# A change to a kernel

A Trainium2 kernel in Tile. Each change is traced through the code before it is run; then its result is given, and at the end why.

## The inputs

From the reference program:

~~~python
D_MODEL = 1024
BATCH = 1
SEQ = 512
DEPTH = 1
DEC_BATCH = 1
DEC_SEQ = 1024
PAST_LEN = 128
HEAD_DIM = 64
N_HEADS_DIL = 8
DIL_WIDTH = N_HEADS_DIL * HEAD_DIM
N_HEADS_GLA = 4
GLA_DK = 64
GLA_DV = 128
GLA_KEY_WIDTH = N_HEADS_GLA * GLA_DK
GLA_WIDTH = N_HEADS_GLA * GLA_DV
GLA_RANK = 16
GLA_TAU = 16.0
GLA_CHUNK = 64
DILATED_PATTERNS = ((128, 1), (512, 4), (2048, 16))
ROT_DIM = HEAD_DIM // 4
ROPE_THETA = 500000.0
D_FF = ((8 * D_MODEL // 3 + 255) // 256) * 256
EPS = 1e-6
NEG_INF = -1e30
PROJ_SPLITS = (DIL_WIDTH, DIL_WIDTH, DIL_WIDTH, GLA_KEY_WIDTH, GLA_KEY_WIDTH, GLA_WIDTH, GLA_WIDTH, 2 * GLA_RANK)
PROJ_WIDTH = sum(PROJ_SPLITS)
PROJ_OFFSETS = tuple(int(o) for o in np.cumsum(PROJ_SPLITS)[:-1])
kernel_name = "hybrid_gla_dilated_encoder"
_drawn_inputs = setup_inputs
def setup_inputs(seed: int = 0) -> dict:
    key = jax.random.key(seed)
    ks = jax.random.split(key, 16)
    f32 = jnp.float32
    nrm = lambda k, shape, scale: jax.random.normal(k, shape, f32) * scale
    gain = lambda k, n: jnp.ones((DEPTH, n), f32) + nrm(k, (DEPTH, n), 0.02)
    return {
        "x_prompt": nrm(ks[0], (BATCH, SEQ, D_MODEL), 1.0),
        "x_sample": nrm(ks[1], (DEC_BATCH, DEC_SEQ, D_MODEL), 1.0),
        "g_mix": gain(ks[2], D_MODEL),
        "w_in": nrm(ks[3], (DEPTH, D_MODEL, PROJ_WIDTH), D_MODEL ** -0.5),
        "w_gate_f": nrm(ks[4], (DEPTH, GLA_RANK, GLA_KEY_WIDTH), GLA_RANK ** -0.5),
        "b_gate_f": nrm(ks[5], (DEPTH, GLA_KEY_WIDTH), 0.1),
        "w_gate_b": nrm(ks[6], (DEPTH, GLA_RANK, GLA_KEY_WIDTH), GLA_RANK ** -0.5),
        "b_gate_b": nrm(ks[7], (DEPTH, GLA_KEY_WIDTH), 0.1),
        "g_gla": gain(ks[8], GLA_DV),
        "w_out": nrm(ks[9], (DEPTH, D_MODEL, D_MODEL), D_MODEL ** -0.5),
        "g_ffn": gain(ks[10], D_MODEL),
        "w_ffn_gate": nrm(ks[11], (DEPTH, D_MODEL, D_FF), D_MODEL ** -0.5),
        "w_ffn_up": nrm(ks[12], (DEPTH, D_MODEL, D_FF), D_MODEL ** -0.5),
        "w_ffn_down": nrm(ks[13], (DEPTH, D_FF, D_MODEL), D_FF ** -0.5),
        "g_final": jnp.ones((D_MODEL,), f32) + nrm(ks[14], (D_MODEL,), 0.02),
    }
def setup_inputs(seed=0):
    import zlib
    import numpy as np
    out = dict(_drawn_inputs(seed))
    spreads = {}
    factors = {'g_mix': 3.054,
     'b_gate_f': 3.951,
     'b_gate_b': 4.172,
     'g_gla': 6.339,
     'g_ffn': 4.206,
     'g_final': 2.873}
    for name, (base, spread) in spreads.items():
        noise = np.random.default_rng([zlib.crc32(name.encode()), seed]).standard_normal(out[name].shape)
        drawn = base * np.exp(spread * noise) if base else spread * noise
        out[name] = __import__('jax').numpy.asarray(drawn.astype(out[name].dtype))
    for name, factor in factors.items():
        out[name] = (out[name] * factor).astype(out[name].dtype)
    return out
~~~

## The kernel

This version passes the check below. Parts that the changes do not touch are left out, as marked.

~~~python
from contextlib import ExitStack
from collections import deque
import numpy as np
import concourse.bass as bass
from concourse import mybir
from concourse.masks import make_identity
F32 = mybir.dt.float32
R32 = mybir.dt.float32r
I32 = mybir.dt.int32
AF = mybir.ActivationFunctionType
ALU = mybir.AluOpType
D = 1024
EPS = 1e-6
SEQS = [(0, 1024), (1024, 512)]
PSUM = bass.MemoryType.PSUM
def f32(ap):
    return ap.bitcast(F32)
def pa_phase(tc, x, w_in, g_mix, w_z, b_z, g_gla, c_bias, c_rope, c_tri, c_msk, catT, bcs, ident):
    nc = tc.nc
    st = ExitStack()
    E = st.enter_context
    sr = ExitStack()
    ER = sr.enter_context
    cst = E(tc.tile_pool(name="pa_c", bufs=1))
    hp = ER(tc.tile_pool(name="pa_h", bufs=8, side="right"))
    wp = ER(tc.tile_pool(name="pa_w", bufs=11, side="right"))
    rp = E(tc.tile_pool(name="pa_raw", bufs=3))
    dp = ER(tc.tile_pool(name="pa_d", bufs=1, side="right"))
    gp = E(tc.tile_pool(name="pa_g", bufs=1))
    tp = E(tc.tile_pool(name="pa_t", bufs=2))
    sp = E(tc.tile_pool(name="pa_s", bufs=3))
    pp = E(tc.tile_pool(name="pa_p", bufs=2))
    sm = E(tc.tile_pool(name="pa_sm", bufs=4))
    pj = E(tc.tile_pool(name="ps_pj", bufs=2, space=PSUM))
    psc = E(tc.tile_pool(name="ps_sc", bufs=2, space=PSUM))
    ptr = E(tc.tile_pool(name="ps_tr", bufs=2, space=PSUM))
    pv_ = E(tc.tile_pool(name="ps_pv", bufs=1, space=PSUM))
    pgl = E(tc.tile_pool(name="ps_gl", bufs=1, space=PSUM))
    V, A, G, PE = nc.vector, nc.scalar, nc.gpsimd, nc.tensor
    mh = cst.tile([128, 1], F32, name="mh")
    one = cst.tile([128, 1], F32, name="one")
    gm = cst.tile([128, 8], F32, name="gm")
    gg = cst.tile([128, 1], F32, name="gg")
    bias = cst.tile([128, 1920], F32, name="bias")
    rope = cst.tile([128, 8, 32], F32, name="rope")
    msk = cst.tile([128, 128], I32, name="msk")
    tri = cst.tile([128, 258], R32, name="tri")
    bz = cst.tile([128, 512], F32, name="bz")
    wz = cst.tile([128, 512], R32, name="wz")
    rstd = cst.tile([128, 12], F32, name="rstd")
    rstd8 = cst.tile([128, 12], F32, name="rstd8")
# ... lines 52 to 54 left out
    def load_consts():
        nc.sync.dma_start(gg, g_gla)
        nc.sync.dma_start(rope, c_rope)
        nc.sync.dma_start(msk, c_msk)
        r = rp.tile([128, 512], F32, tag="raw", name="triraw")
        nc.sync.dma_start(r[:, :258], c_tri)
        A.copy(tri, r[:, :258])
        nc.sync.dma_start(bz, b_z.partition_broadcast(128))
        r = rp.tile([128, 512], F32, tag="raw", name="wzraw")
        V.memset(r, 0.0)
        for i in range(4):
            for d in range(2):
                dst = r[32 * i + 16 * d:32 * i + 16 * d + 16].rearrange("p (h d c) -> p h d c", d=2, c=64)
                nc.sync.dma_start(dst[:, :, d], w_z[d].rearrange("p (h c) -> p h c", c=64))
        A.copy(wz, r)
        V.tensor_tensor(wz[64:128], r[64:128], f32(wz)[64:128], op=ALU.subtract)
        nc.sync.dma_start(bias, c_bias)
    now = [0]
    tasks = {}
    def later(n, fn):
        tasks.setdefault(now[0] + n, []).append(fn)
    hh, hl, xin = {}, {}, {}
    def x_load(s, t):
        T = SEQS[s][0] // 128 + t
        xr = sp.tile([128, D], F32, tag="sc", name="xr")
        nc.sync.dma_start(xr, x[T * 128:(T + 1) * 128, :])
        xin[s, t] = xr
    def x_prep(s, t):
        T = SEQS[s][0] // 128 + t
        xr = xin.pop((s, t))
        h = hp.tile([128, 8, 128], R32, tag="hh", name="hh")
        l = hp.tile([128, 8, 128], R32, tag="hl", name="hl")
        hh[s, t], hl[s, t] = h, l
        for j in range(2):
            p = psc.tile([128, 4, 128], F32, tag="sc", name="pxt")
            for k in range(4):
                PE.transpose(p[:, k, :], xr[:, (4 * j + k) * 128:(4 * j + k + 1) * 128], ident)
            js = slice(4 * j, 4 * j + 4)
            A.copy(h[:, js], p)
            V.tensor_tensor(l[:, js], p, f32(h[:, js]), op=ALU.subtract)
        ss = sm.tile([128, 1], F32, tag="ss", name="ss")
        A.activation(xr, xr, AF.Square, accum_out=ss)
        ms = sm.tile([128, 1], F32, tag="ms", name="ms")
        G.tensor_scalar(ms, ss, 1.0 / D, EPS, op0=ALU.mult, op1=ALU.add)
        G.tensor_tensor(rstd[:, T:T + 1], ms, mh, op=ALU.pow)
        G.tensor_scalar(rstd8[:, T:T + 1], rstd[:, T:T + 1], 0.125, 1.0, op0=ALU.mult, op1=ALU.mult)
    W = {}
    def load_w(s, g, k):
        n = 416 if g == 0 else 384
        r = rp.tile([128, 512], F32, tag="raw", name="wraw")
        nc.sync.dma_start(r[:, :n], w_in[g][:, k, :])
        h = wp.tile([128, 416], R32, tag="wh", name="wh")
        l = wp.tile([128, 416], R32, tag="wl", name="wl")
        A.activation(h[:, :n], r[:, :n], AF.Copy, scale=gm[:, k:k + 1])
        V.scalar_tensor_tensor(l[:, :n], r[:, :n], gm[:, k:k + 1], f32(h)[:, :n], op0=ALU.mult, op1=ALU.subtract)
        W[s, g, k] = (h, l)
    hs = {}
    def gates(s, t, ps):
        t0, S = SEQS[s]
        T = t0 // 128 + t
        g = tp.tile([128, 128], F32, tag="g32", bufs=1, name="g32")
        A.activation(g.rearrange("p (a b) -> p a b", a=4), ps[:, None, 384:416].to_broadcast([128, 4, 32]),
                     AF.Copy, scale=rstd[:, T:T + 1])
        zt = pp.tile([128, 2, 512], F32, tag="pth", name="zt")
        z, m = zt[:, 0], zt[:, 1]
        at = pp.tile([128, 2, 512], R32, tag="ptl", name="lat")
        ah, al = at[:, 0], at[:, 1]
        def a():
            p = ptr.tile([128, 512], F32, tag="tr", name="ptr")
            PE.transpose(p[:, :128], g, ident)
            gs = tp.tile([128, 128], R32, tag="gs", bufs=1, name="gs")
            A.copy(gs, p[:, :128])
            for r in (32, 96):
                V.tensor_tensor(gs[r:r + 32], p[r:r + 32, :128], f32(gs)[r:r + 32], op=ALU.subtract)
            later(2, lambda: b(gs))
        def b(gs):
            p = ptr.tile([128, 512], F32, tag="tr", name="ptr")
            PE.matmul(p, lhsT=gs, rhs=wz, start=True, stop=True)
            V.tensor_tensor(z, p, bz, op=ALU.add)
            V.tensor_scalar(m, z, 0.0, None, op0=ALU.min)
            V.scalar_tensor_tensor(z, m, 2.0, z, op0=ALU.mult, op1=ALU.subtract)
            A.activation(z, z, AF.Exp)
            A.activation(z, z, AF.Ln, bias=one)
            G.tensor_tensor(z, m, z, op=ALU.subtract)
            A.copy(ah, z)
            G.tensor_tensor(al, z, f32(ah), op=ALU.subtract)
            later(6, c)
        def c():
            p = ptr.tile([128, 512], F32, tag="tr", name="ptr")
            for d in range(2):
                v4 = lambda q: q.rearrange("p (h d c) -> p h d c", d=2, c=64)[:, :, d]
                PE.matmul(v4(p), lhsT=tri[:, 128 * d:128 * d + 128], rhs=v4(ah), start=True, stop=False)
                PE.matmul(v4(p), lhsT=tri[:, 128 * d:128 * d + 128], rhs=v4(al), start=False, stop=True)
            A.copy(m, p)
            nc.sync.dma_start(bcs[t0 + t * 128:t0 + t * 128 + 128, :], m)
            p = ptr.tile([128, 512], F32, tag="tr", name="ptr")
            for h in range(4):
                for i, q in enumerate((ah, al)):
                    PE.matmul(p[:, 2 * h:2 * h + 2], lhsT=q[:, 128 * h:128 * h + 128], rhs=tri[:, 256:258],
                              start=(i == 0), stop=(i == 1))
            V.tensor_copy(hs[s][:, :, t, :], p[:, :8].rearrange("p (h c) -> p h c", c=2))
            if t == S // 128 - 1:
                n = t + 1
                r = gp.tile([128, 4, 8], F32, tag="rho", name="rho")
                V.tensor_tensor(r[:, :, :n - 1], hs[s][:, :, 0:n - 1, 1], hs[s][:, :, 1:n, 0], op=ALU.add)
                A.activation(r[:, :, :n - 1], r[:, :, :n - 1], AF.Exp)
                rho[s] = r
        later(1, a)
    rho = {}
    dil = {}
    def d_new(s, g):
        qk = dp.tile([128, 4, 1024], R32, tag="qk", name="qk")
        kl = dp.tile([128, 2, 1024], R32, tag="kl", name="kl")
        v = dp.tile([128, 8, 2, 128], R32, tag="v", name="v")
        dil[s, g] = (qk, kl, v)
    def d_evac(s, g, t, ps):
        T = SEQS[s][0] // 128 + t
        qk, kl, v = dil[s, g]
        a = tp.tile([128, 4, 2, 64], F32, tag="qk32", name="qk32")
        A.activation(a, ps[:, :256].rearrange("p (a d) -> p a d", d=64)[:, :, None, :].to_broadcast([128, 4, 2, 64]),
                     AF.Copy, scale=rstd[:, T:T + 1])
        a = a.rearrange("p a b d -> p (a b) d")
        pv3 = ps[:, 256:384].rearrange("p (h d) -> p h d", d=64)
        A.activation(v[:, t, :, 0:64], pv3, AF.Copy, scale=rstd[:, T:T + 1])
        V.scalar_tensor_tensor(v[:, t, :, 64:128], pv3, rstd[:, T:T + 1], f32(v[:, t, :, 0:64]),
                               op0=ALU.mult, op1=ALU.subtract)
        x16 = a[:, :, 0:16]
        u = tp.tile([128, 8, 16], F32, tag="ru", bufs=1, name="ru")
        w = tp.tile([128, 8, 16], F32, tag="rw", bufs=1, name="rw")
        cs = rope[:, t, :]
        R = G if s == 0 and g == 0 else V
# ... lines 186 to 189 left out
        def tr():
            p = ptr.tile([128, 4, 128], F32, tag="tr", name="ptr")
            for i in range(4):
                PE.transpose(p[:, i, :], a[:, 2 * i:2 * i + 2, :].rearrange("p a b -> p (a b)"), ident)
            sl = slice(t * 128, t * 128 + 128)
            A.copy(qk[:, :, sl], p)
            V.tensor_tensor(kl[:, :, sl], p[:, 2:4], f32(qk[:, 2:4, sl]), op=ALU.subtract)
            V.tensor_tensor(qk[64:128, 0:2, sl], p[64:128, 0:2], f32(qk[64:128, 0:2, sl]), op=ALU.subtract)
        later(4, tr)
    def attend(s, g):
        t0, S = SEQS[s]
# ... lines 201 to 203 left out
        N = len(units)
        scs, pt = {}, {}
        def sc_(j):
            h, t = units[j]
            qs = qk[:, h, t * 128:t * 128 + 128]
            sc = sp.tile([128, 1024], F32, tag="sc", name="sc")
            mx = sm.tile([128, 2], F32, tag="mx", name="mx")
            for c in range(S // 512):
                p = psc.tile([128, 512], F32, tag="sc", name="psc")
# ... lines 213 to 218 left out
            nm = sm.tile([128, 1], F32, tag="nm", name="nm")
# ... lines 220 to 223 left out
            l = sm.tile([128, 1], F32, tag="l", name="l")
            A.activation(sc[:, :S], sc[:, :S], AF.Exp, bias=nm, scale=0.125, accum_out=l)
            rl = sm.tile([128, 1], F32, tag="rl", name="rl")
# ... lines 227 to 229 left out
        def tr_(j):
            sc = scs.pop(j)
            i = j % 2
            if i == 0:
                for jj in range(n // 4):
                    pt[j // 2, jj] = (pp.tile([128, 4, 256], R32, tag="pth", name="pth"),
                                      pp.tile([128, 4, 256], R32, tag="ptl", name="ptl"))
            for jj in range(n // 4):
                p = ptr.tile([128, 4, 128], F32, tag="tr", name="ptr")
# ... lines 239 to 244 left out
        def pv(m):
            h, t = units[2 * m]
            head = 2 * (g // 2) + h
            p = pv_.tile([128, 256], F32, tag="pv", name="pv")
            for k in range(n):
                a, b = pt[m, k // 4]
                PE.matmul(p, lhsT=v[:, k, h, :], rhs=a[:, k % 4, :], start=(k == 0), stop=False)
                PE.matmul(p, lhsT=v[:, k, h, :], rhs=b[:, k % 4, :], start=False, stop=(k == n - 1))
            o = tp.tile([64, 256], F32, tag="oT", name="oT")
            A.copy(o, p[64:128])
            V.tensor_tensor(o, p[0:64], o, op=ALU.add)
            nc.sync.dma_start(catT[64 * head:64 * head + 64, t0 + 128 * t:t0 + 128 * t + 256], o)
# ... lines 257 to 265 left out
    def g_new(s, g):
        d = {}
        for nm in ("qT", "at", "v", "r", "S"):
            d[nm] = gp.tile([128, 8, 128], F32, tag="g" + nm, name="g" + nm)
        gl[s, g] = d
    e_t = {}
    def g_gate(s, g, t):
        t0 = SEQS[s][0]
        hd = g // 2
        e = tp.tile([128, 3, 2, 64], F32, tag="e", name="e")
        nc.sync.dma_start(e[:, 2], bcs[t0 + t * 128:t0 + t * 128 + 128, hd * 128:hd * 128 + 128]
                          .rearrange("t (d c) -> t d c", d=2))
        A.activation(e[:, 0], e[:, 2], AF.Exp)
        A.activation(e[:, 1], e[:, 2], AF.Exp, scale=-1.0)
        e_t[s, g, t] = e
    def g_evac(s, g, t, ps):
        t0, S = SEQS[s]
        T = t0 // 128 + t
# ... lines 284 to 287 left out
        qi = tp.tile([128, 2, 64], F32, tag="qi", name="qi")
        ki = tp.tile([128, 2, 64], F32, tag="ki", name="ki")
# ... lines 290 to 295 left out
        kT = tp.tile([128, 128], F32, tag="kT", name="kT")
        qT = d["qT"][:, t]
        def tr():
            p = ptr.tile([128, 512], F32, tag="tr", name="ptr")
            PE.transpose(p[:, 0:128], qi.rearrange("p a b -> p (a b)"), ident)
            PE.transpose(p[:, 128:256], ki.rearrange("p a b -> p (a b)"), ident)
            A.copy(qT, p[:, 0:128])
            V.tensor_copy(kT, p[:, 128:256])
            later(2, att)
        def att():
            p = pgl.tile([128, 512], F32, tag="gl", name="pgl")
            pb = ptr.tile([128, 512], F32, tag="tr", name="ptr")
# ... lines 308 to 312 left out
            u = gp.tile([128, 8, 128], F32, tag="gu", name="gu") if t == 0 else d["u"]
# ... lines 314 to 325 left out
    def g_scan(s, g):
        n = SEQS[s][1] // 128
        hd = g // 2
        d = gl[s, g]
        u, Sx = d["u"], d["S"]
        r = rho[s]
        for t in range(n - 2, -1, -1):
            G.tensor_scalar(Sx[64:128, t], u[64:128, t + 1], r[64:128, hd, t:t + 1], 1.0, op0=ALU.mult, op1=ALU.mult)
            if t > 0:
                G.tensor_tensor(u[64:128, t], u[64:128, t], Sx[64:128, t], op=ALU.add)
    def g_silu(s, g, c):
        rr = gl[s, g]["r"][:, 4 * c:4 * c + 4].rearrange("p a b -> p (a b)")
        zt = pp.tile([128, 2, 512], F32, tag="pth", name="zt")
        z, m = zt[:, 0], zt[:, 1]
        V.tensor_scalar(m, rr, 0.0, None, op0=ALU.min)
        V.scalar_tensor_tensor(z, m, 2.0, rr, op0=ALU.mult, op1=ALU.subtract)
        A.activation(z, z, AF.Exp)
        A.activation(z, z, AF.Ln, bias=one)
        V.tensor_tensor(z, m, z, op=ALU.subtract)
        A.activation(z, z, AF.Exp)
        G.tensor_tensor(rr, rr, z, op=ALU.mult)
    def g_out(s, g, t):
        t0, S = SEQS[s]
        n = S // 128
        hd = g // 2
        d = gl[s, g]
        p = psc.tile([128, 512], F32, tag="sc", name="pgo")
        PE.matmul(p[:, 0:128], lhsT=d["at"][:, t], rhs=d["v"][:, t], start=True, stop=False)
        r0 = 64 if t == 0 else 0
        r1 = 64 if t == n - 1 else 128
        PE.matmul(p[:, 0:128], lhsT=d["qT"][r0:r1, t], rhs=d["S"][r0:r1, t], start=False, stop=True)
        sq = tp.tile([128, 128], F32, tag="gsq", bufs=4, name="gsq")
        ss = sm.tile([128, 1], F32, tag="ss", name="ss")
        A.activation(sq, p[:, 0:128], AF.Square, accum_out=ss)
        ms = sm.tile([128, 1], F32, tag="ms", name="ms")
        rs = sm.tile([128, 1], F32, tag="rs", name="rs")
        G.tensor_scalar(ms, ss, 1.0 / 128, EPS, op0=ALU.mult, op1=ALU.add)
        G.tensor_tensor(rs, ms, mh, op=ALU.pow)
        V.scalar_tensor_tensor(sq, p[:, 0:128], rs, d["r"][:, t], op0=ALU.mult, op1=ALU.mult)
        def tr():
            p = ptr.tile([128, 512], F32, tag="tr", name="ptr")
            PE.transpose(p[:, 0:128], sq, ident)
            o = tp.tile([128, 128], F32, tag="goT", name="goT")
            A.activation(o, p[:, 0:128], AF.Copy, scale=gg)
            nc.sync.dma_start(catT[512 + 128 * hd:512 + 128 * hd + 128, t0 + 128 * t:t0 + 128 * t + 128], o)
        later(3, tr)
    att = [None, 0.0, 0.0]
    def att_steps():
        if att[0] is None:
            return
        att[2] += att[1]
        while att[2] >= 1.0 and att[0] is not None:
            att[2] -= 1.0
            if next(att[0], "end") == "end":
                att[0] = None
    def att_drain():
        while att[0] is not None:
            if next(att[0], "end") == "end":
                att[0] = None
    def tick():
        for fn in tasks.pop(now[0], ()):
            fn()
        att_steps()
        now[0] += 1
    steps = [(s, g) for s in range(2) for g in range(8)]
    nc.sync.dma_start(gm, g_mix)
    x_load(0, 0)
    for k in range(4):
        load_w(0, 0, k)
    x_load(0, 1)
    x_prep(0, 0)
    for k in range(4, 8):
        load_w(0, 0, k)
    load_consts()
    for si, (s, g) in enumerate(steps):
        t0, S = SEQS[s]
        n = S // 128
        cols = 416 if g == 0 else 384
        nxt = steps[si + 1] if si + 1 < len(steps) else None
        if g == 0:
            hs[s] = gp.tile([128, 4, 8, 2], F32, tag="hs", name="hs")
        if g % 2 == 0:
            d_new(s, g)
        else:
            g_new(s, g)
            g_gate(s, g, 0)
            N = 2 * n + 3
            q = 4 * n
            def start(s=s, g=g, N=N, q=q):
                att[0], att[1], att[2] = attend(s, g - 1), N / (q - 7.0), 0.0
            later(6, start)
        if g % 2 == 0 and si > 0:
            ps_, pg = steps[si - 1]
            m = SEQS[ps_][1] // 128
            later(7, lambda ps_=ps_, pg=pg: g_scan(ps_, pg))
            for c in range(m // 4 - 1, -1, -1):
                later(4, lambda ps_=ps_, pg=pg, c=c: g_silu(ps_, pg, c))
            sp_ = 3 if n == 8 and m == 8 else 2 if m == 4 else 1
            for i in range(m):
                later(9 + sp_ * i, lambda ps_=ps_, pg=pg, t=m - 1 - i: g_out(ps_, pg, t))
        for t in range(n):
            ps = pj.tile([128, 512], F32, tag="pj", name="pj")
            if s == 0 and g == 0:
                if t + 2 < n:
                    x_load(0, t + 2)
            for qd in range(4):
                for k in (2 * qd, 2 * qd + 1):
                    wh, wl = W[s, g, k]
                    a, b = hh[s, t], hl[s, t]
                    for i, (l_, r_) in enumerate(((a, wh), (a, wl), (b, wh))):
                        PE.matmul(ps[:, :cols], lhsT=l_[:, k, :], rhs=r_[:, :cols],
                                  start=(k == 0 and i == 0), stop=(k == 7 and i == 2))
                if s == 0 and g == 0 and qd == 1 and t + 1 < n:
                    x_prep(0, t + 1)
                if qd == 3:
                    if g % 2 == 0:
                        if t == 0:
# ... lines 443 to 445 left out
                        d_evac(s, g, t, ps)
                    else:
                        g_evac(s, g, t, ps)
                        if t + 1 < n:
                            g_gate(s, g, t + 1)
                tick()
                if nxt:
                    j = 4 * (t - (n - 2)) + qd
                    if t == n - 2 and qd >= 1:
                        load_w(*nxt, qd - 1)
                    elif t == n - 1 and qd >= 1:
                        load_w(*nxt, qd + 2)
            if s == 0 and g == 7:
                if 3 <= t < 7:
                    x_load(1, t - 3)
                if t >= 4:
                    x_prep(1, t - 4)
        if nxt:
            for k in (6, 7):
                load_w(*nxt, k)
    att_drain()
    sr.close()
    yield
    s, g = steps[-1]
    while tasks:
        tick()
        yield
    g_scan(s, g)
    g_silu(s, g, 0)
    yield
    yield
    for t in range(3, -1, -1):
        g_out(s, g, t)
        tick()
        yield
        tick()
        yield
    while tasks:
        tick()
        yield
    st.close()
NF = 22
NT = 12
def of_phase(tc, x, catT, w_out, g_ffn, wg, wu, wd, g_fin, y, ident, before):
    nc = tc.nc
    V, A, G, PE = nc.vector, nc.scalar, nc.gpsimd, nc.tensor
    next(before)
    sx = ExitStack()
    so = ExitStack()
    x2p = sx.enter_context(tc.tile_pool(name="of_x2", bufs=1, side="right", reuse_waits="tile"))
    ct = so.enter_context(tc.tile_pool(name="of_ct", bufs=2, side="right", reuse_waits="tile"))
    wo = so.enter_context(tc.tile_pool(name="of_wo", bufs=9, side="right", reuse_waits="tile"))
    x2 = [x2p.tile([128, D], F32, name=f"x2_{i}") for i in range(NT)]
    woh, cat = {}, {}
    def load_wo(half, k):
        raw = ct.tile([128, 512], F32, tag="wraw", name="wraw")
        nc.sync.dma_start(raw, w_out[half, :, k, :])
        h = wo.tile([128, 512], R32, tag="woh", name="woh")
        l = wo.tile([128, 512], R32, tag="wol", name="wol")
        A.copy(h, raw)
        V.tensor_tensor(l, raw, f32(h), op=ALU.subtract)
        woh[half, k] = (h, l)
    def load_cat(half, t):
        raw = ct.tile([128, 8, 128], F32, tag="craw", bufs=1, name="craw")
        nc.sync.dma_start(raw, catT.rearrange("(k p) t -> p k t", p=128)[:, :, t * 128:(t + 1) * 128])
        h = ct.tile([128, 8, 128], R32, tag="ch", name="ch")
        l = ct.tile([128, 8, 128], R32, tag="cl", name="cl")
        A.copy(h, raw)
        V.tensor_tensor(l, raw, f32(h), op=ALU.subtract)
        cat[half, t] = (h, l)
    def o_mm(half, t, ps, k0, k1):
        h, l = cat[half, t]
        for k in range(k0, k1):
            wh, wl = woh[half, k]
            for i, (a, b) in enumerate(((h, wh), (h, wl), (l, wh))):
                PE.matmul(ps, lhsT=a[:, k, :], rhs=b, start=(k == 0 and i == 0), stop=(k == 7 and i == 2))
        if k1 == 8:
            xs = x2[t][:, half * 512:(half + 1) * 512]
            V.tensor_tensor(xs, ps, xs, op=ALU.add)
    load_cat(0, 0)
    for k in range(8):
        load_wo(0, k)
        nc.sync.dma_start(x2[k], x[k * 128:(k + 1) * 128, :])
    load_cat(0, 1)
    for t in range(8, NT):
        nc.sync.dma_start(x2[t], x[t * 128:(t + 1) * 128, :])
    pso = ExitStack()
    pso_p = pso.enter_context(tc.tile_pool(name="ps_o0", bufs=1, space=PSUM)) if False else None
    for _ in before:
        pass
    st = ExitStack()
    E = st.enter_context
    og = E(tc.tile_pool(name="of_g", bufs=2, reuse_waits="tile"))
    small = E(tc.tile_pool(name="of_small", bufs=4, reuse_waits="tile"))
    hpl = E(tc.tile_pool(name="of_h", bufs=1, reuse_waits="tile"))
    psA = E(tc.tile_pool(name="psA", bufs=4, space=PSUM, reuse_waits="tile"))
    psB = E(tc.tile_pool(name="psB", bufs=4, space=PSUM, reuse_waits="tile"))
    mh = small.tile([128, 1], F32, name="mh2", bufs=1)
    V.memset(mh, -0.5)
    hh = [hpl.tile([128, 8, 512], R32, name=f"hh{i}") for i in range(3)]
    hl = [hpl.tile([128, 8, 512], R32, name=f"hl{i}") for i in range(3)]
    gB = og.tile([128, D], F32, tag="g", bufs=1, name="gB")
    nc.sync.dma_start(gB, g_ffn.partition_broadcast(128))
    def rms(t, gain, out):
        ss = small.tile([128, 1], F32, tag="ss", name="ss")
        A.activation(out, x2[t], AF.Square, accum_out=ss)
        ms = small.tile([128, 1], F32, tag="ms", name="ms")
        G.tensor_scalar(ms, ss, 1.0 / D, EPS, op0=ALU.mult, op1=ALU.add)
        r = small.tile([128, 1], F32, tag="rs", name="rs")
        G.tensor_tensor(r, ms, mh, op=ALU.pow)
        V.scalar_tensor_tensor(out, x2[t], r, gain, op0=ALU.mult, op1=ALU.mult)
    h2 = {}
    def o_norm(t):
        h2[t] = og.tile([128, D], F32, tag="h2", bufs=3, name="h2")
        rms(t, gB, h2[t])
    def o_tr(t, j):
        s = h2[t]
        b, o = divmod(t, 4)
        ps = psB.tile([128, 4, 128], F32, tag="b", name="pst")
        for k in range(4):
            PE.transpose(ps[:, k, :], s[:, (4 * j + k) * 128:(4 * j + k + 1) * 128], ident)
        dh = hh[b][:, 4 * j:4 * j + 4, o * 128:(o + 1) * 128]
        dl = hl[b][:, 4 * j:4 * j + 4, o * 128:(o + 1) * 128]
        A.copy(dh, ps)
        V.tensor_tensor(dl, ps, f32(dh), op=ALU.subtract)
    for half in range(2):
        for t in range(NT):
            ps = psA.tile([128, 512], F32, tag="a", name="pso")
            o_mm(half, t, ps, 0, 8)
            nx = half * NT + t + 2
            if nx < 2 * NT:
                load_cat(nx // NT, nx % NT)
            if half == 0 and t == NT - 2:
                load_wo(1, 0)
            if half == 0 and t == NT - 1:
                for k in range(1, 8):
                    load_wo(1, k)
            if half == 1:
                o_norm(t)
                if t >= 2:
                    o_tr(t - 2, 0)
                    o_tr(t - 2, 1)
    so.close()
    sf = ExitStack()
    wp = sf.enter_context(tc.tile_pool(name="fw", bufs=3, side="right", reuse_waits="tile"))
    dp = sf.enter_context(tc.tile_pool(name="fd", bufs=3, side="right", reuse_waits="tile"))
    ap_ = sf.enter_context(tc.tile_pool(name="fa", bufs=2, side="right", reuse_waits="tile"))
    W = {}
    def load_gu(f, which):
        raw = wp.tile([128, 8, 128], F32, tag="raw", name="raw")
        nc.sync.dma_start(raw, (wg if which == 0 else wu)[f])
        h = wp.tile([128, 8, 128], R32, tag="gh", name="gh")
        l = wp.tile([128, 8, 128], R32, tag="gl", name="gl")
        A.copy(h, raw)
        V.tensor_tensor(l, raw, f32(h), op=ALU.subtract)
        W[f, which] = (h, l)
    def load_d(f):
        raw = wp.tile([128, D], F32, tag="raw", name="raw")
        nc.sync.dma_start(raw, wd[f])
        r = []
        for j in range(2):
            h = dp.tile([128, 512], R32, tag="dh", name="dh")
            l = dp.tile([128, 512], R32, tag="dl", name="dl")
            rr = raw[:, j * 512:(j + 1) * 512]
            A.copy(h, rr)
            V.tensor_tensor(l, rr, f32(h), op=ALU.subtract)
            r.append((h, l))
        W[f, 2] = r
    act = {}
    def gu(f, tb, extra=()):
        pss = []
        ex = list(extra)
        for w in range(2):
            ps = psA.tile([128, 512], F32, tag="a", name="psg")
            wh, wl = W[f, w]
            for k in range(8):
                for i, (a, b) in enumerate(((wh, hh), (wh, hl), (wl, hh))):
                    PE.matmul(ps, lhsT=a[:, k, :], rhs=b[tb][:, k, :], start=(k == 0 and i == 0),
                              stop=(k == 7 and i == 2))
                if k in (3, 7) and ex:
                    ex.pop(0)()
            pss.append(ps)
        s = ap_.tile([128, 512], F32, tag="s", name="s")
        A.activation(s, pss[0], AF.Silu)
        V.tensor_tensor(s, pss[1], s, op=ALU.mult)
        h = ap_.tile([128, 512], R32, tag="ah", name="ah")
        l = ap_.tile([128, 512], R32, tag="al", name="al")
        A.copy(h, s)
        V.tensor_tensor(l, s, f32(h), op=ALU.subtract)
        act[f, tb] = (h, l)
    def dn(f, tb):
        h, l = act.pop((f, tb))
        for o in range(4):
            for j in range(2):
                dh, dl = W[f, 2][j]
                ps = psB.tile([128, 512], F32, tag="b", name="psd")
                sl = slice(o * 128, (o + 1) * 128)
                PE.matmul(ps, lhsT=h[:, sl], rhs=dh, start=True, stop=False)
                PE.matmul(ps, lhsT=h[:, sl], rhs=dl, start=False, stop=False)
                PE.matmul(ps, lhsT=l[:, sl], rhs=dh, start=False, stop=True)
                xs = x2[tb * 4 + o][:, j * 512:(j + 1) * 512]
                V.tensor_tensor(xs, ps, xs, op=ALU.add)
            if f == NF - 1:
                t = tb * 4 + o
                out = og.tile([128, D], F32, tag="h2", bufs=3, name="yo")
                rms(t, gF, out)
                nc.sync.dma_start(y[t * 128:(t + 1) * 128, :], out)
    load_gu(0, 0)
    load_gu(0, 1)
    prev = None
    for f in range(NF):
        for tb in range(3):
            if f == 0 and tb == 0:
                gu(f, tb, [lambda t=t, j=j: o_tr(t, j) for t in (NT - 2, NT - 1) for j in range(2)])
                gF = og.tile([128, D], F32, tag="g", bufs=1, name="gF")
                nc.sync.dma_start(gF, g_fin.partition_broadcast(128))
            else:
                gu(f, tb)
            if tb == 0:
                load_d(f)
            if prev:
                dn(*prev)
            prev = (f, tb)
            if f + 1 < NF and tb >= 1:
                load_gu(f + 1, tb - 1)
    dn(*prev)
    sf.close()
    st.close()
    sx.close()
def consts():
    f=np.float32
    d=np.arange(1920)[None,:]-896-np.arange(128)[:,None]
    ad=abs(d)
    m=(ad<=64).astype(int)+((d%4==0)&(ad<=256))+((d%16==0)&(ad<=1024))
# ... lines 680 to 686 left out
    tb=((i[:,None]>=i[None,:]).astype(f)-(i[:,None]>=64).astype(f))/16
# ... lines 688 to 691 left out
def layout_win(w):
# ... lines 693 to 697 left out
    for i in range(4):
# ... lines 699 to 701 left out
        out.append(np.ascontiguousarray(np.concatenate(p,-1)))
        out.append(np.ascontiguousarray(np.concatenate([qa[...,b],ka[...,b],va[...,a],ra[...,a]],-1)))
    return out
def encoder_layer(tc, a, y):
    with tc.tile_pool(name="ident", bufs=1) as c:
        ident = c.tile([128, 128], F32, name="ident")
        make_identity(tc.nc, ident)
        catT = tc.dram_tile([1024, 1536], F32, name="catT")
        bcs = tc.dram_tile([1536, 512], F32, name="bcs")
        with tc.manual_schedule(engines={mybir.EngineType.PE}):
            pa = pa_phase(tc, a["x"], [a[f"w_in{i}"] for i in range(8)], a["g_mix"], a["w_z"], a["b_z"],
                          a["g_gla"], a["c_bias"], a["c_rope"], a["c_tri"], a["c_msk"], catT, bcs, ident)
            of_phase(tc, a["x"], catT, a["w_out"], a["g_ffn"], a["w_gate"], a["w_up"], a["w_down"],
                     a["g_final"], y, ident, pa)
def layout(i):
    x = np.concatenate([i["x_sample"][0], i["x_prompt"][0]], 0)
    bias, rope, tri, msk = consts()
    a = {
        "x": x,
        "g_mix": i["g_mix"][0].reshape(8, 128).T,
        "w_z": np.stack([i["w_gate_f"][0], i["w_gate_b"][0]]),
        "b_z": np.stack([i["b_gate_f"][0].reshape(4, 64), i["b_gate_b"][0].reshape(4, 64)], 1).reshape(512),
        "g_gla": i["g_gla"][0].reshape(128, 1),
        "w_out": i["w_out"][0].reshape(8, 128, 2, 512).transpose(2, 1, 0, 3),
        "g_ffn": i["g_ffn"][0],
        "w_gate": i["w_ffn_gate"][0].reshape(8, 128, 22, 128).transpose(2, 1, 0, 3),
        "w_up": i["w_ffn_up"][0].reshape(8, 128, 22, 128).transpose(2, 1, 0, 3),
        "w_down": i["w_ffn_down"][0].reshape(22, 128, 1024),
        "g_final": i["g_final"],
        "c_bias": bias, "c_rope": rope, "c_tri": tri, "c_msk": msk,
    }
    for j, w in enumerate(layout_win(i["w_in"][0])):
        a[f"w_in{j}"] = w
    return {k: np.ascontiguousarray(v) for k, v in a.items()}
def kernel(**inputs):
# ... lines 737 to 739 left out
    arrays = layout({k: np.asarray(v) for k, v in inputs.items()})
    nc = _bacc.Bacc("TRN2", target_bir_lowering=False, num_devices=1, dynamic_dma_scratch_size=1024)
    args = {
        k: nc.dram_tensor(f"in_{k}", v.shape, mybir.dt.from_np(v.dtype), kind="ExternalInput").ap()
        for k, v in arrays.items()
    }
    y = nc.dram_tensor("out_y", (1536, 1024), F32, kind="ExternalOutput").ap()
# ... lines 747 to 752 left out
~~~

## The check

Each version is built for the chip and then run in the instruction-level simulator with its race detector on. The run must end, and the outputs must be finite and agree with the reference within bounds. A version can fail by a data race, a semaphore race, a deadlock, NaN or inf, wrong values, a read of memory that it has not written, or a refusal by the build. The simulator fills memory that was never written with NaN and refuses most reads of bytes that still belong to an earlier tile. Tile gives a tile its slot at its first write; tiles of one tag take their slots in the order in which the code first writes them, while other ready work may be reordered; a deadlock over slots is found when the kernel is built.

## Change 1, to the kernel above

~~~diff
--- before.py
+++ after.py
@@ -99,9 +99,10 @@
         G.tensor_tensor(rstd[:, T:T + 1], ms, mh, op=ALU.pow)
         G.tensor_scalar(rstd8[:, T:T + 1], rstd[:, T:T + 1], 0.125, 1.0, op0=ALU.mult, op1=ALU.mult)
     W = {}
-    def load_w(s, g, k):
+    def load_w(s, g, k, r=None):
         n = 416 if g == 0 else 384
-        r = rp.tile([128, 512], F32, tag="raw", name="wraw")
+        if r is None:
+            r = rp.tile([128, 512], F32, tag="raw", name="wraw")
         nc.sync.dma_start(r[:, :n], w_in[g][:, k, :])
         h = wp.tile([128, 416], R32, tag="wh", name="wh")
         l = wp.tile([128, 416], R32, tag="wl", name="wl")
@@ -115,10 +116,11 @@
         g = tp.tile([128, 128], F32, tag="g32", bufs=1, name="g32")
         A.activation(g.rearrange("p (a b) -> p a b", a=4), ps[:, None, 384:416].to_broadcast([128, 4, 32]),
                      AF.Copy, scale=rstd[:, T:T + 1])
-        zt = pp.tile([128, 2, 512], F32, tag="pth", name="zt")
-        z, m = zt[:, 0], zt[:, 1]
-        at = pp.tile([128, 2, 512], R32, tag="ptl", name="lat")
-        ah, al = at[:, 0], at[:, 1]
+        bz_, bl_ = (pp, "pth"), (pp, "ptl")
+        if s == 0 and t == 2:
+            bz_, bl_ = (gp, "gqT"), (gp, "gat")
+        if s == 0 and t == 3:
+            bz_, bl_ = (gp, "gv"), (gp, "gr")
         def a():
             p = ptr.tile([128, 512], F32, tag="tr", name="ptr")
             PE.transpose(p[:, :128], g, ident)
@@ -128,6 +130,10 @@
                 V.tensor_tensor(gs[r:r + 32], p[r:r + 32, :128], f32(gs)[r:r + 32], op=ALU.subtract)
             later(2, lambda: b(gs))
         def b(gs):
+            zt = bz_[0].tile([128, 2, 512], F32, tag=bz_[1], name="zt")
+            z, m = zt[:, 0], zt[:, 1]
+            at = bl_[0].tile([128, 2, 512], R32, tag=bl_[1], name="lat")
+            ah, al = at[:, 0], at[:, 1]
             p = ptr.tile([128, 512], F32, tag="tr", name="ptr")
             PE.matmul(p, lhsT=gs, rhs=wz, start=True, stop=True)
             V.tensor_tensor(z, p, bz, op=ALU.add)
@@ -138,8 +144,8 @@
             G.tensor_tensor(z, m, z, op=ALU.subtract)
             A.copy(ah, z)
             G.tensor_tensor(al, z, f32(ah), op=ALU.subtract)
-            later(6, c)
-        def c():
+            later(9 if s == 0 and t < 4 else 6, lambda: c(m, ah, al))
+        def c(m, ah, al):
             p = ptr.tile([128, 512], F32, tag="tr", name="ptr")
             for d in range(2):
                 v4 = lambda q: q.rearrange("p (h d c) -> p h d c", d=2, c=64)[:, :, d]
@@ -153,12 +159,12 @@
                     PE.matmul(p[:, 2 * h:2 * h + 2], lhsT=q[:, 128 * h:128 * h + 128], rhs=tri[:, 256:258],
                               start=(i == 0), stop=(i == 1))
             V.tensor_copy(hs[s][:, :, t, :], p[:, :8].rearrange("p (h c) -> p h c", c=2))
-            if t == S // 128 - 1:
-                n = t + 1
-                r = gp.tile([128, 4, 8], F32, tag="rho", name="rho")
-                V.tensor_tensor(r[:, :, :n - 1], hs[s][:, :, 0:n - 1, 1], hs[s][:, :, 1:n, 0], op=ALU.add)
-                A.activation(r[:, :, :n - 1], r[:, :, :n - 1], AF.Exp)
-                rho[s] = r
+            if t == 0:
+                rho[s] = gp.tile([128, 4, 8], F32, tag="rho", name="rho")
+            else:
+                r = rho[s][:, :, t - 1]
+                V.tensor_tensor(r, hs[s][:, :, t - 1, 1], hs[s][:, :, t, 0], op=ALU.add)
+                A.activation(r, r, AF.Exp)
         later(1, a)
     rho = {}
     dil = {}
@@ -388,14 +394,17 @@
         att_steps()
         now[0] += 1
     steps = [(s, g) for s in range(2) for g in range(8)]
+    x_load(0, 0)
     nc.sync.dma_start(gm, g_mix)
-    x_load(0, 0)
-    for k in range(4):
-        load_w(0, 0, k)
-    x_load(0, 1)
     x_prep(0, 0)
-    for k in range(4, 8):
-        load_w(0, 0, k)
+    big = [pp.tile([128, 2, 512], F32, tag="pth", name="wraw2") for _ in range(2)]
+    raws = [None, None, big[0][:, 0], big[0][:, 1], big[1][:, 0], big[1][:, 1], None, None]
+    for k in range(8):
+        load_w(0, 0, k, raws[k])
+        if k == 2:
+            x_load(0, 1)
+    x_prep(0, 1)
+    x_load(0, 2)
     load_consts()
     for si, (s, g) in enumerate(steps):
         t0, S = SEQS[s]
@@ -422,21 +431,31 @@
                 later(4, lambda ps_=ps_, pg=pg, c=c: g_silu(ps_, pg, c))
             sp_ = 3 if n == 8 and m == 8 else 2 if m == 4 else 1
             for i in range(m):
-                later(9 + sp_ * i, lambda ps_=ps_, pg=pg, t=m - 1 - i: g_out(ps_, pg, t))
+                later((10 if m == 8 else 9) + sp_ * i, lambda ps_=ps_, pg=pg, t=m - 1 - i: g_out(ps_, pg, t))
+        def mm(ps, t, k):
+            wh, wl = W[s, g, k]
+            a, b = hh[s, t], hl[s, t]
+            for i, (l_, r_) in enumerate(((a, wh), (a, wl), (b, wh))):
+                PE.matmul(ps[:, :cols], lhsT=l_[:, k, :], rhs=r_[:, :cols],
+                          start=(k == 0 and i == 0), stop=(k == 7 and i == 2))
+        first = {}
+        if si == 0:
+            for t in range(2):
+                first[t] = pj.tile([128, 512], F32, tag="pj", name="pj")
+            for k in range(8):
+                for t in range(2):
+                    mm(first[t], t, k)
         for t in range(n):
-            ps = pj.tile([128, 512], F32, tag="pj", name="pj")
+            ps = first[t] if t in first else pj.tile([128, 512], F32, tag="pj", name="pj")
             if s == 0 and g == 0:
-                if t + 2 < n:
-                    x_load(0, t + 2)
+                if t + 3 < n:
+                    x_load(0, t + 3)
             for qd in range(4):
-                for k in (2 * qd, 2 * qd + 1):
-                    wh, wl = W[s, g, k]
-                    a, b = hh[s, t], hl[s, t]
-                    for i, (l_, r_) in enumerate(((a, wh), (a, wl), (b, wh))):
-                        PE.matmul(ps[:, :cols], lhsT=l_[:, k, :], rhs=r_[:, :cols],
-                                  start=(k == 0 and i == 0), stop=(k == 7 and i == 2))
-                if s == 0 and g == 0 and qd == 1 and t + 1 < n:
-                    x_prep(0, t + 1)
+                if t not in first:
+                    for k in (2 * qd, 2 * qd + 1):
+                        mm(ps, t, k)
+                if s == 0 and g == 0 and qd == 1 and t + 2 < n:
+                    x_prep(0, t + 2)
                 if qd == 3:
                     if g % 2 == 0:
                         if t == 0:
@@ -465,7 +484,7 @@
                 load_w(*nxt, k)
     att_drain()
     sr.close()
-    yield
+    yield pj
     s, g = steps[-1]
     while tasks:
         tick()
@@ -489,50 +508,62 @@
 def of_phase(tc, x, catT, w_out, g_ffn, wg, wu, wd, g_fin, y, ident, before):
     nc = tc.nc
     V, A, G, PE = nc.vector, nc.scalar, nc.gpsimd, nc.tensor
-    next(before)
+    pj = next(before)
     sx = ExitStack()
     so = ExitStack()
-    x2p = sx.enter_context(tc.tile_pool(name="of_x2", bufs=1, side="right", reuse_waits="tile"))
+    xr_p = sx.enter_context(tc.tile_pool(name="of_xr", bufs=1, side="right", reuse_waits="tile"))
     ct = so.enter_context(tc.tile_pool(name="of_ct", bufs=2, side="right", reuse_waits="tile"))
-    wo = so.enter_context(tc.tile_pool(name="of_wo", bufs=9, side="right", reuse_waits="tile"))
-    x2 = [x2p.tile([128, D], F32, name=f"x2_{i}") for i in range(NT)]
+    wo = so.enter_context(tc.tile_pool(name="of_wo", bufs=1, side="right", reuse_waits="tile"))
+    sw = ExitStack()
+    wr = sw.enter_context(tc.tile_pool(name="of_wr", bufs=5, side="right", reuse_waits="tile"))
+    x2 = [xr_p.tile([128, D], F32, name=f"x2_{i}") for i in range(2)]
     woh, cat = {}, {}
-    def load_wo(half, k):
-        raw = ct.tile([128, 512], F32, tag="wraw", name="wraw")
-        nc.sync.dma_start(raw, w_out[half, :, k, :])
-        h = wo.tile([128, 512], R32, tag="woh", name="woh")
-        l = wo.tile([128, 512], R32, tag="wol", name="wol")
+    def load_wo(k):
+        raw = wr.tile([128, D], F32, tag="wraw", name="wraw")
+        nc.sync.dma_start(raw, w_out[k])
+        h = wo.tile([128, D], R32, name=f"woh{k}")
+        l = wo.tile([128, D], R32, name=f"wol{k}")
         A.copy(h, raw)
         V.tensor_tensor(l, raw, f32(h), op=ALU.subtract)
-        woh[half, k] = (h, l)
-    def load_cat(half, t):
+        woh[k] = (h, l)
+    def load_cat(t):
         raw = ct.tile([128, 8, 128], F32, tag="craw", bufs=1, name="craw")
         nc.sync.dma_start(raw, catT.rearrange("(k p) t -> p k t", p=128)[:, :, t * 128:(t + 1) * 128])
         h = ct.tile([128, 8, 128], R32, tag="ch", name="ch")
         l = ct.tile([128, 8, 128], R32, tag="cl", name="cl")
         A.copy(h, raw)
         V.tensor_tensor(l, raw, f32(h), op=ALU.subtract)
-        cat[half, t] = (h, l)
-    def o_mm(half, t, ps, k0, k1):
-        h, l = cat[half, t]
+        cat[t] = (h, l)
+    def o_mm(t, ps, k0, k1):
+        h, l = cat[t]
         for k in range(k0, k1):
-            wh, wl = woh[half, k]
+            wh, wl = woh[k]
             for i, (a, b) in enumerate(((h, wh), (h, wl), (l, wh))):
-                PE.matmul(ps, lhsT=a[:, k, :], rhs=b, start=(k == 0 and i == 0), stop=(k == 7 and i == 2))
+                for j in range(2):
+                    PE.matmul(ps[j], lhsT=a[:, k, :], rhs=b[:, j * 512:(j + 1) * 512],
+                              start=(k == 0 and i == 0), stop=(k == 7 and i == 2))
         if k1 == 8:
-            xs = x2[t][:, half * 512:(half + 1) * 512]
-            V.tensor_tensor(xs, ps, xs, op=ALU.add)
-    load_cat(0, 0)
-    for k in range(8):
-        load_wo(0, k)
-        nc.sync.dma_start(x2[k], x[k * 128:(k + 1) * 128, :])
-    load_cat(0, 1)
-    for t in range(8, NT):
+            for j in range(2):
+                xs = x2[t][:, j * 512:(j + 1) * 512]
+                V.tensor_tensor(xs, ps[j], xs, op=ALU.add)
+    load_wo(0)
+    load_cat(0)
+    for k in range(1, 8):
+        load_wo(k)
+    sw.close()
+    load_cat(1)
+    for t in range(2):
         nc.sync.dma_start(x2[t], x[t * 128:(t + 1) * 128, :])
-    pso = ExitStack()
-    pso_p = pso.enter_context(tc.tile_pool(name="ps_o0", bufs=1, space=PSUM)) if False else None
+    work = [(t, k) for t in range(2) for k in range(8)]
+    ps = None
+    nb = 0
     for _ in before:
-        pass
+        nb += 1
+        if nb > 3 and work:
+            t, k = work.pop(0)
+            if k == 0:
+                ps = [pj.tile([128, 512], F32, tag="pj", name="pso") for _ in range(2)]
+            o_mm(t, ps, k, k + 1)
     st = ExitStack()
     E = st.enter_context
     og = E(tc.tile_pool(name="of_g", bufs=2, reuse_waits="tile"))
@@ -542,9 +573,12 @@
     psB = E(tc.tile_pool(name="psB", bufs=4, space=PSUM, reuse_waits="tile"))
     mh = small.tile([128, 1], F32, name="mh2", bufs=1)
     V.memset(mh, -0.5)
-    hh = [hpl.tile([128, 8, 512], R32, name=f"hh{i}") for i in range(3)]
-    hl = [hpl.tile([128, 8, 512], R32, name=f"hl{i}") for i in range(3)]
+    x2 += [hpl.tile([128, D], F32, name=f"x2_{i}") for i in range(2, NT)]
+    hh = [hpl.tile([128, 8, 512], R32, name=f"hh{i}") for i in range(2)]
+    hl = [hpl.tile([128, 8, 512], R32, name=f"hl{i}") for i in range(2)]
     gB = og.tile([128, D], F32, tag="g", bufs=1, name="gB")
+    for t in range(2, 4):
+        nc.sync.dma_start(x2[t], x[t * 128:(t + 1) * 128, :])
     nc.sync.dma_start(gB, g_ffn.partition_broadcast(128))
     def rms(t, gain, out):
         ss = small.tile([128, 1], F32, tag="ss", name="ss")
@@ -568,28 +602,34 @@
         dl = hl[b][:, 4 * j:4 * j + 4, o * 128:(o + 1) * 128]
         A.copy(dh, ps)
         V.tensor_tensor(dl, ps, f32(dh), op=ALU.subtract)
-    for half in range(2):
-        for t in range(NT):
-            ps = psA.tile([128, 512], F32, tag="a", name="pso")
-            o_mm(half, t, ps, 0, 8)
-            nx = half * NT + t + 2
-            if nx < 2 * NT:
-                load_cat(nx // NT, nx % NT)
-            if half == 0 and t == NT - 2:
-                load_wo(1, 0)
-            if half == 0 and t == NT - 1:
-                for k in range(1, 8):
-                    load_wo(1, k)
-            if half == 1:
-                o_norm(t)
-                if t >= 2:
-                    o_tr(t - 2, 0)
-                    o_tr(t - 2, 1)
+    for t, k in work:
+        if k == 0:
+            ps = [pj.tile([128, 512], F32, tag="pj", name="pso") for _ in range(2)]
+        o_mm(t, ps, k, k + 1)
+    for t in range(2):
+        o_norm(t)
+    for t in range(2, NT):
+        if t == 2:
+            load_cat(2)
+        if t + 1 < NT:
+            load_cat(t + 1)
+        if t + 2 < NT:
+            nc.sync.dma_start(x2[t + 2], x[(t + 2) * 128:(t + 3) * 128, :])
+        ps = [psA.tile([128, 512], F32, tag="a", name="pso") for _ in range(2)]
+        o_mm(t, ps, 0, 8)
+        if t < 8:
+            o_norm(t)
+        if t - 2 < 8:
+            o_tr(t - 2, 0)
+            o_tr(t - 2, 1)
     so.close()
     sf = ExitStack()
     wp = sf.enter_context(tc.tile_pool(name="fw", bufs=3, side="right", reuse_waits="tile"))
     dp = sf.enter_context(tc.tile_pool(name="fd", bufs=3, side="right", reuse_waits="tile"))
     ap_ = sf.enter_context(tc.tile_pool(name="fa", bufs=2, side="right", reuse_waits="tile"))
+    h3 = sf.enter_context(tc.tile_pool(name="of_h3", bufs=1, side="right", reuse_waits="tile"))
+    hh.append(h3.tile([128, 8, 512], R32, name="hh2"))
+    hl.append(h3.tile([128, 8, 512], R32, name="hl2"))
     W = {}
     def load_gu(f, which):
         raw = wp.tile([128, 8, 128], F32, tag="raw", name="raw")
@@ -597,7 +637,7 @@
         h = wp.tile([128, 8, 128], R32, tag="gh", name="gh")
         l = wp.tile([128, 8, 128], R32, tag="gl", name="gl")
         A.copy(h, raw)
-        V.tensor_tensor(l, raw, f32(h), op=ALU.subtract)
+        G.tensor_tensor(l, raw, f32(h), op=ALU.subtract)
         W[f, which] = (h, l)
     def load_d(f):
         raw = wp.tile([128, D], F32, tag="raw", name="raw")
@@ -608,7 +648,7 @@
             l = dp.tile([128, 512], R32, tag="dl", name="dl")
             rr = raw[:, j * 512:(j + 1) * 512]
             A.copy(h, rr)
-            V.tensor_tensor(l, rr, f32(h), op=ALU.subtract)
+            G.tensor_tensor(l, rr, f32(h), op=ALU.subtract)
             r.append((h, l))
         W[f, 2] = r
     act = {}
@@ -655,8 +695,13 @@
     prev = None
     for f in range(NF):
         for tb in range(3):
-            if f == 0 and tb == 0:
-                gu(f, tb, [lambda t=t, j=j: o_tr(t, j) for t in (NT - 2, NT - 1) for j in range(2)])
+            if f == 0 and tb < 2:
+                ts = range(8 + 2 * tb, 10 + 2 * tb)
+                for t in ts:
+                    o_norm(t)
+                gu(f, tb, [lambda t=t, j=j: o_tr(t, j) for t in ts for j in range(2)])
+            elif f == 0 and tb == 2:
+                gu(f, tb)
                 gF = og.tile([128, D], F32, tag="g", bufs=1, name="gF")
                 nc.sync.dma_start(gF, g_fin.partition_broadcast(128))
             else:
@@ -722,7 +767,7 @@
         "w_z": np.stack([i["w_gate_f"][0], i["w_gate_b"][0]]),
         "b_z": np.stack([i["b_gate_f"][0].reshape(4, 64), i["b_gate_b"][0].reshape(4, 64)], 1).reshape(512),
         "g_gla": i["g_gla"][0].reshape(128, 1),
-        "w_out": i["w_out"][0].reshape(8, 128, 2, 512).transpose(2, 1, 0, 3),
+        "w_out": i["w_out"][0].reshape(8, 128, 1024),
         "g_ffn": i["g_ffn"][0],
         "w_gate": i["w_ffn_gate"][0].reshape(8, 128, 22, 128).transpose(2, 1, 0, 3),
         "w_up": i["w_ffn_up"][0].reshape(8, 128, 22, 128).transpose(2, 1, 0, 3),
~~~

### Trace

1. Hunks in the diff's order.
   - `load_w` takes an optional raw buffer `r`.
   - `gates`: `zt`/`lat` move into `b`. For s=0, t=2 and 3 they take `gp` tags gqT/gat and gv/gr. `c` takes arguments and is delayed 9 ticks for s=0, t<4.
   - `rho` is built a column per `t`.
   - Prologue: two `pth` tiles serve as raw buffers for k=2..5; x loads and preps run one tile further ahead.
   - `g_out` starts at 10 for m=8. `mm`/`first` interleave t=0,1 on two `pj` tiles.
   - `yield pj`: `of_phase` takes `pj`; x2 is split 2+10; `w_out` is loaded once in full width; `work` spreads o_mm for t=0,1 over the tail; hh/hl block 2 moves to `of_h3`.
   - The low parts in `load_gu`/`load_d` move to `G`; norms of tiles 8..11 move into f=0; `w_out` is relaid as (8,128,1024).

2. Raw buffers. `raws` gives k=0,1,6,7 to `rp` (3 slots) and k=2..5 to halves of `big`. Each half is 512 floats, and the DMA and both readers use `[:, :416]`, so only written columns are read. Two tiles fill the two `pth` slots. The next `pth` writer is `b` for t=0, after the readers of k=5 in code order, and these readers do not depend on it by data. No cycle arises.

3. Gate slots. Is a slot still held when the next owner needs it? `gates` for tile t runs at tick 4t+3 (its call is left out; qd==3 is the only point where `ps` is complete). Then a is at 4t+4, b at 4t+6, and c at 4t+15 for t<4, else 4t+12.
   - b: 6,10,14,18,22,26,30,34. c: 15,19,23,27,28,32,36,40.
   - `pth`/`ptl` go to t=0,1,4,5,6,7. t=4 (22) follows c(0) at 15; t=5 (26) follows c(1) at 19; t=6 (30) follows c(4) at 28; t=7 (34) follows c(5) at 32.
   - Two slots suffice with PE kept in program order.
   - Attention starts at tick 38 with rate 19/25; its first step is at 39 and the second at 40, after c(7) in that tick's task list. It is c(7) that frees the last slot, as it was at tick 40 before.

4. Borrowed `gp` tags. `[128,2,512]` is 4096 bytes, as is `[128,8,128]`. c(2) at 23 and c(3) at 27 are the last readers. `g_new(0,1)` is called at tick 32 and its tiles are first written at tick 35 or later. First-write order and release order agree. `later(..., lambda: c(m, ah, al))` binds that call's own locals.

5. `rho`. c runs in order of t (15..40), so hs column t-1 exists before column t. Column t-1 gets hs[t-1,1]+hs[t,0], the same sum as the vector form. `g_scan` reads columns 0..n-2, all written. For s=1 c(1) is at base+16; `g_scan(0,7)`, last reader of the old tile, is at base+7. The single slot turns over in order.

6. x tiles. Loads 0,1,2 before the loop, then t+3 for t=0..4; preps 0,1 before, then t+2 for t=0..5. `sp` tag sc has three slots, and x_load(0,3) reuses the slot of tile 0, already prepped. t=2's `mm` uses hh[0,2] from t=0.

7. `first`. Two tiles of 2048 bytes per partition each occupy one bank, both `pj` slots. Interleaved groups each set `start` at k=0 in their own bank. The Trainium skill's PSUM page limits the clear to the bank of the output, so neither group clears the other. t=2's tile waits for evacuation of t=0, emitted at t=0 qd==3. Sound.

8. `g_out` at 10. With m=8, n=8 the last is 10+21=31, inside the step. With m=8, n=4 the last is at base+17, in the next step; the `v` and `r` tiles of (1,1) can be written only in `g_evac` at base+19, and the rest later still. All reads come first.

9. Right-side space at handover. Freed: hp 65536 + wp 36608 + dp 32768 = 134912. New: xr 8192 + ct 20480 + wo 65536 + wr 20480 = 114688. Fits. `sw.close()` pops the topmost pool.

10. Later space. Output projection: left og 16384 + of_h 40960+65536 = 122880; right 8192+20480+65536 = 94208; sum 217088. FFN: right 8192+36864+12288+12288+32768 = 102400, with 122880 makes 225280. The old peak was 114688 + 49152+61440 = 225280, with the same small pool and `ident`. Equal in both bytes and extra pools.

11. Tail work. load_cat(0),(1) read tokens 0..255 of catT; sequence 0's writers are all emitted before the first yield, `g_out(0,7)` included. `o_mm` on t=0 takes both `pj` slots; t=1 takes them after the adds at k=7. woh0..7 have distinct names in a bufs=1 pool, and each is written from a loaded raw.

12. Can work be left when the generator closes `pj`? Yields after the first: n1 for pending tasks, 2, 8, and 2 for the last transpose at +3. Work starts at the fourth, so 16 items need 19 yields, or n1≥7. `g_evac` runs at E-1, its `tr` at some delay d, `att` 2 later, so n1 is at least d+2. The line that sets d is left out. If d is 4, only (1,7) is left. t=1's k=0 needs nb=12, always reached, so no new tile is requested from the closed pool; only matmuls on existing tiles and the adds could trail. These precede the first psA/psB writes on PE in program order, but how a closed pool's tile is treated is not shown. It stays a risk, not a finding.

13. Projection loop. t=2 loads cat 2 and 3, t=3 loads 4, up to 11. Both ch/cl slots were used by t=0,1, done before. x2[2],[3] are loaded beforehand, then t+2 up to 11. h2 has three slots: norms 0,1,2, then o_tr(0) at t=2 frees one for norm 3; norm 7 at t=7, transposes 6 and 7 at t=8, 9. Blocks 0 and 1 are complete before the FFN.

14. Block 2. f=0, tb=0 norms 8,9 and pops four transposes at k=3,7 of both passes; tb=1 does 10,11. `hh2` is complete before tb=2 reads it. dn(0,0) changes only x2[0..3], so those norms see unmodified rows. gF replaces gB at tb=2, after norm 11, before its reader at f=21.

15. `G.tensor_tensor(l, raw, f32(h))` uses SBUF operands only, with the same output type as the existing `G.tensor_tensor(al, z, f32(ah))`. The Trainium skill's GPSIMD page bars PSUM, and none is touched. `w_out[k]` is [128,1024], matching the raw; slice j is columns 512j onward, equal to the old halves.

16. Weighing: no certain fault was met. The riskiest accesses are matmuls of `work` trailing past the close of `pj` (step 12), bounded by k=0 of t=1 being reached at nb=12. For the gate buffers, c(3) at tick 27 against first writes at 35 closes the matter. The forecast is a pass, with step 12 as the reservation.

Verdict before the run: it passes the check (chance of passing: 73 in 100).

### Result

The version passed the check.

## Why change 1 passed

A near version deadlocked:

~~~text
DeadlockException: Deadlock detected!
Tile gv_1014 (needed by I-1068, InstActivation from kernel.py::300) is waiting for a slot of tag 'gv' (without tag= or offset=, a tile's tag is its name) of pool 'pa_g' (bufs=1); all of that tag's slots are held by zt_1046.
Tile wh_2154 (needed by I-2156, InstActivation from kernel.py::109) is waiting for a slot of tag 'wh' (without tag= or offset=, a tile's tag is its name) of pool 'pa_w' (bufs=11); all of that tag's slots are held by wh_1002, wh_1008, wh_2001, wh_2013, wh_2072, wh_821, wh_845, wh_896, wh_921, wh_945, wh_996.
[cut]
~~~

From that version to this one:

~~~diff
--- before.py
+++ after.py
@@ -118,7 +118,7 @@
                      AF.Copy, scale=rstd[:, T:T + 1])
         bz_, bl_ = (pp, "pth"), (pp, "ptl")
-        if s == 0 and t % 4 == 2:
+        if s == 0 and t == 2:
             bz_, bl_ = (gp, "gqT"), (gp, "gat")
-        if s == 0 and t % 4 == 3:
+        if s == 0 and t == 3:
             bz_, bl_ = (gp, "gv"), (gp, "gr")
         def a():
@@ -145,5 +145,5 @@
             A.copy(ah, z)
             G.tensor_tensor(al, z, f32(ah), op=ALU.subtract)
-            later(9 if s == 0 else 6, lambda: c(m, ah, al))
+            later(9 if s == 0 and t < 4 else 6, lambda: c(m, ah, al))
         def c(m, ah, al):
             p = ptr.tile([128, 512], F32, tag="tr", name="ptr")
@@ -515,8 +515,10 @@
     ct = so.enter_context(tc.tile_pool(name="of_ct", bufs=2, side="right", reuse_waits="tile"))
     wo = so.enter_context(tc.tile_pool(name="of_wo", bufs=1, side="right", reuse_waits="tile"))
+    sw = ExitStack()
+    wr = sw.enter_context(tc.tile_pool(name="of_wr", bufs=5, side="right", reuse_waits="tile"))
     x2 = [xr_p.tile([128, D], F32, name=f"x2_{i}") for i in range(2)]
     woh, cat = {}, {}
     def load_wo(k):
-        raw = ct.tile([128, D], F32, tag="wraw", bufs=1, name="wraw")
+        raw = wr.tile([128, D], F32, tag="wraw", name="wraw")
         nc.sync.dma_start(raw, w_out[k])
         h = wo.tile([128, D], R32, name=f"woh{k}")
@@ -545,12 +547,12 @@
                 xs = x2[t][:, j * 512:(j + 1) * 512]
                 V.tensor_tensor(xs, ps[j], xs, op=ALU.add)
+    load_wo(0)
     load_cat(0)
-    load_wo(0)
-    load_wo(1)
+    for k in range(1, 8):
+        load_wo(k)
+    sw.close()
+    load_cat(1)
     for t in range(2):
         nc.sync.dma_start(x2[t], x[t * 128:(t + 1) * 128, :])
-    for k in range(2, 8):
-        load_wo(k)
-    load_cat(1)
     work = [(t, k) for t in range(2) for k in range(8)]
     ps = None
@@ -558,5 +560,5 @@
     for _ in before:
         nb += 1
-        if nb > 2 and work:
+        if nb > 3 and work:
             t, k = work.pop(0)
             if k == 0:
~~~

The easiest place to break is the gate scratch borrowed from the one-slot `pa_g` tags. `if s == 0 and t == 3:` takes "gv" only for tile 3: `b` writes it at tick 18 and `c` last uses it at 27. The first `g_evac` of step (0,1) comes at tick 35, so the slot is free.

The near version's `t % 4 == 3` also sent tile 7 there. Its `b` runs at tick 34, one tick before `g_evac`, and its `c` at 43. By first-write order zt_1046 gets the slot and the gv tile waits, as the message says.

The likely rest of the cycle, which the message does not spell out: PE keeps code order. The t=2 matmuls of step (0,1), written from tick 40, need the `pj` slot of t=0. Its evacuation includes, likely, the blocked activation I-1068, whose line is not printed. PE therefore never reaches `c` of tile 7, which would free zt_1046. The waiting `wh` tile is likely a consequence of the stalled matmuls.

The message shows half of the rule, that a bufs=1 tag has one holder; the other half is that Tile releases a tile only after its last use. A delay of 6 alone puts that `c` at tick 40, still behind those matmuls (not run).

On a chip. No chip run of this version is shown, and a pass in the simulator leaves that open.

The trace in hindsight. The forecast was right. Step 4 decided it, with step 3's ticks: 27 against 35 recounts correctly. One aside is false: step 3 says that `qd==3` is the only point where `ps` is complete, but tiles 0 and 1 of step (0,0) now have all their matmuls issued before the loop. That leaves the call of `gates` at 4t+3 an assumption for them, and it does not touch tiles 3 and 7. The space sums (134912, 114688, 217088, 225280) and the yield count of n1+12 also recount.

The result settles step 12's doubt for this build: any work trailing past the close of `pj` is accepted, or none trails. It does not show which. Steps 3, 4, 8 and 12 leaned on left-out lines: where `gates` is called, the attention driver, the writes in `g_evac` and the delay of its `tr`. Step 3 did not establish which attention step first writes "pth". The trace did not ask what tile 7 in "gv" would have done.

To carry over. When scratch borrows a bufs=1 tag, compare its last use in every trip with the owner's first write. Check too whether an engine kept in code order must pass work that depends on the owner before it reaches that last use.
